# A change to a kernel

A Trainium2 kernel in raw Bass for eight cores. Each change is traced through the code before it is run; then its result is given, and at the end why.

## The inputs

From the reference program:

~~~python
D_MODEL = 1024
BATCH = 8
SEQ = 4096
DEPTH = 2
D_MIX = D_MODEL
D_FOURIER = D_MIX // 2
F_GROUPS = 4
F_GROUP_DIM = D_FOURIER // F_GROUPS
D_GLA_V = D_MIX - D_FOURIER
GLA_HEADS = 4
DV_HEAD = D_GLA_V // GLA_HEADS
DK_HEAD = DV_HEAD // 2
D_GLA_K = GLA_HEADS * DK_HEAD
GATE_RANK = 16
GATE_LOGIT_NORMALIZER = 16.0
CHUNK = 64
D_FF = -(-8 * D_MODEL // (3 * 256)) * 256
EPS = 1e-6
IN_SIZES = (D_FOURIER, D_GLA_K, D_GLA_K, D_GLA_V, D_GLA_V, GATE_RANK, GATE_RANK)
IN_COLS = sum(IN_SIZES)
IN_OFFSETS = tuple(int(o) for o in np.cumsum(IN_SIZES)[:-1])
def setup_inputs(seed: int = 0) -> dict:
    key = jax.random.key(seed)
    ks = jax.random.split(key, 16)
    nrm = lambda k, shape, scale: jax.random.normal(k, shape, jnp.float32) * scale
    gain = lambda k: 1.0 + 0.02 * jax.random.normal(k, (DEPTH, D_MODEL), jnp.float32)
    return {
        "x": jax.random.normal(ks[0], (BATCH, SEQ, D_MODEL), jnp.float32),
        "norm_mix_pre": gain(ks[1]),
        "w_in": nrm(ks[2], (DEPTH, D_MODEL, IN_COLS), D_MODEL ** -0.5),
        "w_alpha_fwd": nrm(ks[3], (DEPTH, GATE_RANK, D_GLA_K), GATE_RANK ** -0.5),
        "b_alpha_fwd": nrm(ks[4], (DEPTH, D_GLA_K), 0.1),
        "w_alpha_bwd": nrm(ks[5], (DEPTH, GATE_RANK, D_GLA_K), GATE_RANK ** -0.5),
        "b_alpha_bwd": nrm(ks[6], (DEPTH, D_GLA_K), 0.1),
        "gla_out_norm": 1.0 + 0.02 * jax.random.normal(ks[7], (DEPTH, DV_HEAD), jnp.float32),
        "w_out": nrm(ks[8], (DEPTH, D_MIX, D_MODEL), D_MIX ** -0.5),
        "norm_mix_post": gain(ks[9]),
        "norm_ffn_pre": gain(ks[10]),
        "w_ffn_gate": nrm(ks[11], (DEPTH, D_MODEL, D_FF), D_MODEL ** -0.5),
        "w_ffn_up": nrm(ks[12], (DEPTH, D_MODEL, D_FF), D_MODEL ** -0.5),
        "w_ffn_down": nrm(ks[13], (DEPTH, D_FF, D_MODEL), D_FF ** -0.5),
        "norm_ffn_post": gain(ks[14]),
    }
~~~

## The kernel

This version passes the check below. Parts that the changes do not touch are left out, as marked.

~~~python
import numpy as np
import ml_dtypes
import concourse.bass as bass
import concourse.mybir as mybir
from concourse.bass_utils import run_bass_kernel_spmd
F32 = mybir.dt.float32
BF16 = mybir.dt.bfloat16
AF = mybir.ActivationFunctionType
ALU = mybir.AluOpType
S = 4096
D = 1024
NT = S // 128
DFF = 2816
NF = DFF // 128
INC = 2080
EPS = 1e-6
DEPTH = 2
ARENA_COLS = 52736
FOLD = [(hf, j) for hf in range(2) for j in range(4)]
# ... lines 20 to 26 stand in the diff
        "square": (6, 9, 12, 15), "norm": (7, 10, 13, 16), "gate": (8, 11, 14, 17), "back": (9, 12, 15, 18)}
TURN, TAIL = 12, 33
DFT_AT = (0, 1, 3, 4, 6, 7, 9, 10, 12, 14, 15, 17, 18, 20, 21, 23, 24)
FOLD_AT = (26, 26, 27, 27, 28, 28, 30, 30)
FOLD_BANK = (0, 1, 2, 4, 5, 6, 0, 1)
SLOT = (0, 2, 1, 3)
class Sig:
    def __init__(self, nc, name, plan, step=1):
        self.name, self.step, self.n = name, step, 0
        self.sem = nc.alloc_semaphore(name)
        self.table = {}
        self.plan = plan.get(name)
    def __call__(self, *key):
        self.n += self.step
        self.table[key] = self.n
        return self.sem, self.step
    def at(self, *key):
        return self.step if self.plan is None else self.plan[key]
class Waits:
    def __init__(self, e):
        self.e, self.met = e, {}
    def wait_ge(self, sig, *key):
        v = sig.at(*key)
        if self.met.get(sig.name, 0) < v:
            self.met[sig.name] = v
            self.e.wait_ge(sig.sem, v)
def emit(nc, plan):
    sigs = {}
    def sig(name, step=1):
        sigs[name] = Sig(nc, name, plan, step)
        return sigs[name]
# ... lines 58 to 62 left out
    norm_mix_pre = dt_in("norm_mix_pre", [DEPTH, D])
    w_in = dt_in("w_in", [DEPTH, D, INC])
    w_af = dt_in("w_alpha_fwd", [DEPTH, 16, 256])
    b_af = dt_in("b_alpha_fwd", [DEPTH, 256])
    w_ab = dt_in("w_alpha_bwd", [DEPTH, 16, 256])
    b_ab = dt_in("b_alpha_bwd", [DEPTH, 256])
    gla_on = dt_in("gla_out_norm", [DEPTH, 128])
    w_out = dt_in("w_out", [DEPTH, D, D])
    norm_mix_post = dt_in("norm_mix_post", [DEPTH, D])
    norm_ffn_pre = dt_in("norm_ffn_pre", [DEPTH, D])
    w_gate = dt_in("w_ffn_gate", [DEPTH, D, DFF])
    w_up = dt_in("w_ffn_up", [DEPTH, D, DFF])
    w_down = dt_in("w_ffn_down", [DEPTH, DFF, D])
    norm_ffn_post = dt_in("norm_ffn_post", [DEPTH, D])
    c_ident = dt_in("c_ident", [128, 128], BF16)
    c_mz = dt_in("c_mz", [128, 4, 512], BF16)
    c_fw = dt_in("c_fw", [128, 4, 512], BF16)
    c_sgn = dt_in("c_sgn", [128, 1])
    c_alt = dt_in("c_alt", [128, 2], BF16)
    c_amul = dt_in("c_amul", [128, 4])
    c_dft0 = dt_in("c_dft0", [2, 1024, 512], BF16)
    c_dft1 = dt_in("c_dft1", [2, 1024, 1024], BF16)
    c_dft2 = dt_in("c_dft2", [2, 512, 512], BF16)
    c_tri = dt_in("c_tri", [2, 128, 128], BF16)
    y_out = nc.dram_tensor("y", [S, D], F32, kind="ExternalOutput").ap()
    def scratch(name, shape, dt):
        return nc.dram_tensor(name, shape, dt, kind="Internal").ap()
    xb_d = scratch("xb_d", [S, D], F32)
    q_d, k_d = (scratch(n, [8, 128, 1024], BF16) for n in ("q_d", "k_d"))
# ... lines 92 to 98 stand in the diff
    class Space:
        def __init__(self, lo, hi):
            self.p, self.hi = lo, hi
        def f32(self, cols, parts=128):
            a = self.p
            self.p += cols
            assert self.p <= self.hi, (self.p, self.hi)
            return arena[0:parts, a:a + cols]
        def bf16(self, cols, parts=128):
            a = self.p
            self.p += (cols + 1) // 2
            assert self.p <= self.hi, (self.p, self.hi)
            return arena[0:parts, a:self.p].bitcast(BF16)
        def ring(self, n, cols, dt=F32, parts=128):
            return [self.f32(cols, parts) if dt == F32 else self.bf16(cols, parts) for _ in range(n)]
    R1 = 1600
    sp = Space(0, R1)
    identb = sp.bf16(128)
    nw = sp.f32(16)
    wpost = sp.f32(1024)
    wonorm = sp.f32(2)
# ... lines 120 to 136 left out
    a_hTv = [h.rearrange("p (c t) -> p c t", c=8) for h in (sp.bf16(8 * 512), a_hT1)]
# ... lines 138 to 164 left out
    hb0 = [Space(a, a + 512).bf16(1024) for a in (FW0 + 512, FW0 + 1536, FW0 + 3072, FW0 + 3584)]
# ... lines 166 to 188 left out
    wdv = sp.bf16(NF * 1024).rearrange("p (c n) -> p c n", c=NF)
# ... lines 190 to 193 left out
    guv = [b.rearrange("p (u c n) -> p u c n", u=2, c=8) for b in sp.ring(3, 2 * 8 * 256, BF16)]
    e_hTv = sp.bf16(8 * 512).rearrange("p (c t) -> p c t", c=8)
    assert sp.p == YB_END + 8192
    uTv = sp.bf16(NF * 512).rearrange("p (f t) -> p f t", f=NF)
# ... lines 198 to 205 left out
    def tok(n):
        return slice(n * 128, (n + 1) * 128)
    def ss_col(l, what, tl):
        c = l * 128 + {"a": 0, "d": 32, "e": 64, "f": 96}[what] + tl
        return ss_all[:, c:c + 1]
    s_ident, s_const = sig("ident_in", 16), sig("const_in", 16)
    s_ss0 = sig("ss_cleared")
    s_sq = sig("act_sumsq")
    s_ms2 = sig("act_lnms")
    s_rms = sig("act_rinv")
    s_hb = sig("dve_hb")
    s_phase = sig("phase_end")
    s_x = dma_sigs("x_in", 4)
    s_w = dma_sigs("w_in", 5)
    s_wpa = sig("wpre_mix_in", 16)
    s_mz = sig("mz_in", 16)
    s_wfT = sig("pe_wfT")
    s_wfT_act, s_wfT_dve = sig("act_wfT"), sig("dve_wfT")
    s_wz = sig("pe_wz")
    s_wz_act, s_wz_dve = sig("act_wz"), sig("dve_wz")
# ... lines 226 to 231 stand in the diff
    s_pA_dve = sig("dve_proj_out")
    s_bf = sig("dve_bfly")
    s_ms, s_arms = sig("pool_meansq"), sig("pool_rinv")
    s_oq, s_ok, s_ov = (dma_sigs(n + "_stored", 2) for n in ("q", "k", "v"))
    s_oa = sig("a_stored", 16)
    s_osg, s_oof = sig("sg_stored", 16), sig("of_stored", 16)
    s_m0 = sig("mat0_in", 16)
    s_m2 = sig("mat2_in", 16)
    s_m1 = dma_sigs("mat1_in", 2)
    s_fw = sig("fw_in", 16)
    s_psF = sig("pe_wofold")
    s_wp_act = sig("act_wfold")
    s_psB = sig("pe_seqdft")
    s_yB_act = sig("act_seqdft_out")
    s_yB_dve = sig("dve_seqdft_out")
    s_cG, s_wal = sig("gla_const_in", 16), sig("walpha_in", 16)
    s_w0, s_q0 = sig("dve_walpha_zero"), sig("pool_qe_zero")
    s_ld = {n: sig(n + "_in", 16) for n in ("q", "k", "v", "a")}
    s_lsg, s_lof = dma_sigs("sg_in", 2), dma_sigs("of_in", 2)
    s_pl, s_pc, s_pt, s_ps, s_pk, s_po, s_pT = (sig("pe_" + n) for n in ("logit", "cum", "kturn", "score", "kv", "o", "yturn"))
# ... lines 252 to 256 left out
    s_wd = sig("wdown_in", 16)
    s_gc = sig("gu_cast", 16)
    s_gu = dma_sigs("gu_in", 3)
# ... lines 260 to 282 left out
    def due(table, what, k, g):
        return [g * len(table[what]) + m for m, place in enumerate(table[what]) if place == k]
    def decay_bank(dr, u):
        return bank[4 if dr == 0 or u < 2 else 4 + u if u < 4 else 1 + 2 * (u % 2)]
    def buffers(dr, u):
        if dr == 1 and u >= 2:
            return bw_at, 0
        return fw_at, u // 2 % 2 if dr == 0 else 1
    def unit_before(dr, u, n):
        if dr == 1 and u < n:
            dr, u = 0, u + 16
        return (dr, u - n) if u >= n else None
    def chunk_before(dr, ch, n):
        if dr == 1 and ch < n:
            dr, ch = 0, ch + NT
        return (dr, ch - n) if ch >= n else None
    def y_bank(ch):
        return bank[3 if ch < 4 else 4 + ch % 2].bitcast(BF16)
    def rows(g, j):
        return tok((7 - g) * 4 + j)
    def pos(dr, n):
# ... lines 304 to 309 stand in the diff
        return [u for u, place in enumerate(table) if place == k]
    def wout_out(l, u):
        return s_wp_act, l, u
    def wfT_out(l, c):
        return (s_wfT_act if c % 2 else s_wfT_dve), l, c
    def fold_bank(l, c):
        return bank[c % 4 + (4 if l == 0 else 0)]
    def wfT_bank(l, c):
        return fold_bank(l, c).bitcast(BF16)[:, c // 4 * 512:c // 4 * 512 + 512]
    def wz_out(l, c):
        return (s_wz_act if c % 2 else s_wz_dve), l, c
    def seq_out(l, u):
        return (s_yB_act if u % 2 else s_yB_dve), l, u
    SEQ = [(0, 2, 0), (0, 3, 0), (0, 0, 0), (0, 1, 0), (9, 0, 0)] + [(2, c, 0) for c in range(4)] + [(1, c, h) for c in range(4) for h in range(2)]
    def seq_sign(c):
        return -1.0 if c == 0 else sgn if c == 1 else 1.0
    def seq_pieces(u):
        r, c, h = SEQ[u]
        y, sg = YTs[:, c, :], seq_sign(c)
        if r == 0:
            return [(slice(0, 512), y[:, 0:2048:4], 1.0), (slice(511, 0, -1), y[:, 2052:4096:4], sg)]
# ... lines 331 to 337 left out
    def w_in_of(bi):
        lo, hi = WBLK[bi]
        return wa if bi == 4 else winv[:, :, lo:hi]
    def x0_in(l, j):
        return (s_x[j], 0, 0) if l == 0 else (s_rx, l - 1, "f", NT - 4 + j)
    def pe_prog(e):
        w = Waits(e)
        def project(l, t, k):
# ... lines 346 to 348 left out
            pb, hTv = bank[1 + n % 3], a_hTv[t % 2]
            for c in range(8):
                if k < 4:
                    i = e.matmul(pb, lhsT=winv[:, c, 512 + k * 128:640 + k * 128], rhs=hTv[:, c, :], start=c == 0, stop=c == 7)
                elif k < 16:
                    lo = (0, 1024, 1536)[k // 4 - 1]
                    i = e.matmul(pb, lhsT=hTv[:, c, tok(k % 4)], rhs=winv[:, c, lo:lo + 512], start=c == 0, stop=c == 7)
# ... lines 356 to 358 left out
        def fold_turn(l):
            w.wait_ge(s_w[0], l)
            for c in range(8):
                for g in range(4):
                    i = e.transpose(out=wfT_bank(l, c)[:, g * 128:(g + 1) * 128], in_=winv[:, c, g * 128:(g + 1) * 128], identity=identb)
# ... lines 364 to 391 left out
        def cum(l, dr, u):
# ... lines 393 to 395 left out
            for p in range(2):
                for n in range(2):
                    i = e.matmul(decay_bank(dr, u)[:, tok(p * 2 + n)], lhsT=B.lap[u % 2][:, n * 256 + p * 128:n * 256 + p * 128 + 128], rhs=tri[dr], start=True, stop=True)
            i.then_inc(*s_pc(l, dr, u))
        def turn_k(l, dr, u):
# ... lines 401 to 403 left out
            tp = bank[4].bitcast(BF16)
            for n in range(2):
                for p in range(2):
                    i = e.transpose(out=tp[:, tok(n * 2 + p)], in_=B.ke[u % 2][:, p, tok(n)], identity=identb)
            i.then_inc(*s_pt(l, dr, u))
        def score(l, dr, ch):
# ... lines 410 to 416 left out
            for p in range(2):
                i = e.matmul(bank[5][:, p * 256:(p + 1) * 256], lhsT=B.ke[u % 2][:, p, tok(n)], rhs=B.qe[u % 2][:, p * 2 + n, :, :], start=True, stop=True)
            i.then_inc(*s_ps(l, dr, ch))
        def kv(l, dr, u):
# ... lines 421 to 426 left out
            for n in range(2):
                v = B.v[slot][:, pos(dr, u) * 2 + n, :]
                for h in range(4):
                    i = e.matmul(bank[6][(h % 2) * 64:(h % 2) * 64 + 64, tok(n * 2 + h // 2)], lhsT=B.kt[u % len(B.kt)][:, n * 256 + h * 64:n * 256 + h * 64 + 64], rhs=v[:, tok(h)], start=True, stop=True)
            i.then_inc(*s_pk(l, dr, u))
        def out(l, dr, ch):
# ... lines 433 to 444 left out
            for h in range(4):
                i = e.matmul(bank[7][:, tok(h)], lhsT=B.att[ch % 2][:, tok(h)], rhs=v[:, tok(h)], start=True, stop=ch == 0)
                if ch >= 1:
                    i = e.matmul(bank[7][:, tok(h)], lhsT=B.qe[u % 2][:, h // 2 * 2 + n, h % 2, :], rhs=state[dr][1][ch % 2][:, tok(h // 2)], start=False, stop=True)
# ... lines 449 to 454 left out
            for u in due(places, "turn", k, g):
                turn_k(l, dr, u)
            for ch in due(places, "score", k, g):
                score(l, dr, ch)
            for u in due(places, "kv", k, g):
                kv(l, dr, u)
            for ch in due(places, "out", k, g):
                out(l, dr, ch)
            for ch in due(places, "back", k, g):
                if dr == 1:
                    turn_y(l, ch)
        def turn_y(l, ch):
            w.wait_ge(s_y, l, ch)
            if 1 <= ch < 4:
                w.wait_ge(s_yg, l, ch - 1)
            elif ch >= 6:
                w.wait_ge(s_yg, l, ch - 2)
            for h in range(4):
                i = e.transpose(out=y_bank(ch)[:, tok(h)], in_=(g_y if ch >= 4 else g_y0)[:, tok(h)], identity=identb)
            i.then_inc(*s_pT(l, ch))
# ... lines 475 to 482 stand in the diff
                    if t == 0 and k % 4 == 0 and k != 4:
                        w.wait_ge(s_w[max(1, k // 4)], l)
                    if t == 0 and k == 4 and l == 0:
                        fold_turn(0)
                        fold_mul(0)
                    project(l, t, k)
                    if t > 0:
                        attend(l, 0, t - 1, k, AT17)
            def transform(u):
                w.wait_ge(s_bf, l, "y", 7)
                r, c, h = SEQ[u]
                if u >= 3:
                    w.wait_ge(*seq_out(l, u - 3))
                pb = bank[u % 3]
                cs = slice(c * 128, (c + 1) * 128)
                if r == 0:
                    w.wait_ge(s_m0, l, 1)
                    for t in range(8):
                        i = e.matmul(pb, lhsT=zq[:, t, 2, cs], rhs=m0v[0 if c >= 2 else 1][:, t, :], start=t == 0, stop=t == 7 and c != 1)
                    if c == 1:
                        for t in range(8):
                            i = e.matmul(pb, lhsT=y0n[:, t, :], rhs=m0v[0][:, t, :], start=False, stop=t == 7)
                elif r == 9:
                    for n, src in enumerate((None, 2, 3)):
                        for t in range(8):
                            lhs = y0n[:, t, :] if src is None else zq[:, t, 2, src * 128:(src + 1) * 128]
# ... lines 509 to 520 left out
            def fold_out(u):
# ... lines 522 to 534 left out
                for g in gs:
                    i = e.matmul(bank[FOLD_BANK[u]], lhsT=fw[:, g, j * 128:(j + 1) * 128], rhs=woutv[:, g, hf * 512:(hf + 1) * 512], start=g == gs[0], stop=g == gs[-1])
# ... lines 537 to 547 left out
            def outproj(g, j):
# ... lines 549 to 551 left out
                elif g > 0:
                    w.wait_ge(s_u, l, (g - 1) * NF + 20 + j)
                w.wait_ge(s_yg, l, g * 4 + 3)
                w.wait_ge(*((s_ytg, l, g) if g else (s_ytg0, l)))
                for hf in range(2):
                    hs = slice(hf * 512, (hf + 1) * 512)
                    for c in range(8):
                        src = ygv[:, c - 4, tok(j)] if c >= 4 else ytg[:, c, tok(j)]
                        i = e.matmul(bank[(j % 2) * 2 + hf], lhsT=src, rhs=woutv[:, c, hs], start=c == 0, stop=c == 7)
                i.then_inc(*s_psD(l, tl))
            def turn_h(j):
                tp = bank[(4, 5, 0, 2)[j]].bitcast(BF16)
                if j >= 2:
                    w.wait_ge(s_rt1, l, "d", j)
                w.wait_ge(s_hb, l, "e", j)
                for c in range(8):
                    i = e.transpose(out=tp[:, c * 128:(c + 1) * 128], in_=r_hb[j % 2][:, c * 128:(c + 1) * 128], identity=identb)
                i.then_inc(*s_tr(l, j))
            def down(g, j):
# ... lines 571 to 574 left out
                for hf in range(2):
                    for f in range(NF):
                        i = e.matmul(bank[b0 + hf], lhsT=uTv[:, f, j * 128:(j + 1) * 128], rhs=wdv[:, f, hf * 512:(hf + 1) * 512], start=f == 0, stop=f == NF - 1)
# ... lines 578 to 588 left out
            for g in range(8):
                w.wait_ge(s_hTe, l, g, 3)
                for f in range(NF):
                    pg, pu = bank[(f % 2) * 2], bank[1 + (f % 2) * 2]
                    n = g * NF + f
                    pr = g * NP + f // 2
                    wv, fs = guv[pr % 3], slice((f % 2) * 128, (f % 2) * 128 + 128)
                    w.wait_ge(s_gu[pr % 3], l, pr)
# ... lines 597 to 614 left out
                nxt = g + 1 < 8
                if nxt:
                    outproj(g + 1, 0)
                    outproj(g + 1, 1)
                w.wait_ge(s_u, l, g * NF + NF - 1)
                w.wait_ge(s_wd, l, NF - 1)
                down(g, 0)
                if nxt:
# ... lines 623 to 632 left out
                if not nxt and l + 1 < DEPTH:
                    fold_turn(l + 1)
                down(g, 3)
            if l + 1 < DEPTH:
# ... lines 637 to 642 left out
    def act_prog(e):
        w = Waits(e)
        def sumsq(l, what, tl, src, junk):
            col = ss_col(l, what, tl)
            e.activation(out=junk, in_=src, func=AF.Square, accum_out=col).then_inc(*s_sq(l, what, tl))
# ... lines 648 to 674 left out
        def keep_o(l, ch):
# ... lines 676 to 679 left out
            e.copy(out=ofst[:, ch % 4, :], in_=bank[7]).then_inc(*s_of(l, 0, ch))
        def square_o(l, ch):
            w.wait_ge(s_os, l, 1, ch)
            e.activation(out=bank[7], in_=os_of(ch), func=AF.Square).then_inc(*s_osq(l, ch))
# ... lines 684 to 689 left out
                if dr == 0:
                    keep_o(l, ch)
            for ch in due(places, "square", k, g):
                if dr == 1:
                    square_o(l, ch)
        e.dma_start(out=wpost, in_=norm_mix_pre[0:1, :].to_broadcast([128, 1024])).then_inc(*s_wpa(0))
        w.wait_ge(s_ss0)
        def sq_a(l, t, j):
            hb = a_hb[j] if t else hb0[j]
            if t == 0:
                w.wait_ge(*x0_in(l, j))
            else:
                w.wait_ge(s_x[j], l, t)
            if t >= 2:
                w.wait_ge(s_hT[j], l, t - 1)
            e.activation(out=hb, in_=a_xt[j] if t else xs[j], func=AF.Square, accum_out=ss_col(l, "a", t * 4 + j)).then_inc(*s_sq(l, "a", t * 4 + j))
        def put_wfT(l, c):
            w.wait_ge(s_wfT, l, 7)
            e.copy(out=wfT[:, c, :], in_=wfT_bank(l, c)).then_inc(*s_wfT_act(l, c))
        def put_wz(l, c):
            w.wait_ge(s_wz, l, c)
# ... lines 711 to 716 stand in the diff
        for l in range(DEPTH):
            e.dma_start(out=nwv[:, l, :], in_=norm_ffn_pre[l].rearrange("(c p) -> p c", p=128), allow_slow_non_contiguous=True).then_inc(*s_const("ffn", l))
            e.dma_start(out=wonorm[:, l:l + 1], in_=gla_on[l].rearrange("(p o) -> p o", o=1), allow_slow_non_contiguous=True).then_inc(*s_const(6 + l))
        w.wait_ge(s_const, 7)
        for l in range(DEPTH):
            def evict(t, k):
                n = t * 17 + k
                w.wait_ge(s_psA, l, n)
                src = bank[1 + n % 3]
                if k in (1, 3):
                    st, used, kept = ((fw_at.q, s_qe, s_oq), (fw_at.k, s_ke, s_ok))[k // 2]
                    if t >= 2:
                        w.wait_ge(used, l, 0, t * 2 - 3)
                        w.wait_ge(kept[t % 2], l, t - 2)
                    i = e.activation(out=st[t % 2][:, :, 1, :], in_=src.rearrange("p (f t) -> p f t", f=2), func=AF.Copy, scale=0.125 if k == 1 else 1.0)
                elif k < 8:
                    i = e.copy(out=zq[:, t % 2 * 4 + k - 4, SLOT[t // 2], :], in_=src)
                elif k < 12:
                    if t >= 2:
                        w.wait_ge(s_po, l, 0, t * 4 - 5)
                        w.wait_ge(s_ov[t % 2], l, t - 2)
                    i = e.copy(out=fw_at.v[t % 2][:, k - 8, :], in_=src)
                else:
                    if t > 0:
                        w.wait_ge(s_osg, l, t - 1)
                    i = e.activation(out=sgst[:, k - 12, :], in_=src, func=AF.Silu)
# ... lines 743 to 756 left out
            def fold_wout(u):
                hf, j = FOLD[u]
                w.wait_ge(s_psF, l, u // 4 * 4 + 3)
                e.copy(out=woutv[:, j, hf * 512:(hf + 1) * 512], in_=bank[FOLD_BANK[u]]).then_inc(*s_wp_act(l, u))
            for k in range(TAIL):
                for u in placed(DFT_AT, k):
                    if u % 2:
                        w.wait_ge(s_psB, l, u)
                        for cols, out, sign in seq_pieces(u):
                            i = e.activation(out=out, in_=bank[u % 3][:, cols], func=AF.Copy, scale=sign)
# ... lines 767 to 800 left out
            for g in range(8):
                for f in range(NF):
                    n = g * NF + f
# ... lines 804 to 806 left out
                    e.activation(out=r_sg[f % 2], in_=bank[(f % 2) * 2], func=AF.Silu).then_inc(*s_silu(l, n))
                    if g + 1 < 8:
                        attend(l, 1, g + 1, f, AT22)
                nxt = g + 1 < 8
                w.wait_ge(s_u, l, g * NF + NF - 1)
                if nxt:
# ... lines 813 to 817 left out
                if nxt:
# ... lines 819 to 823 left out
                ahead = not nxt and l + 1 < DEPTH
# ... lines 825 to 846 left out
    def dve_prog(e):
# ... lines 848 to 877 left out
        def keep_k(l, dr, u):
# ... lines 879 to 884 left out
            e.tensor_copy(out=B.kt[u % n], in_=bank[4].bitcast(BF16)[:, 0:512]).then_inc(*s_kt(l, dr, u))
        def mask_att(l, dr, ch):
# ... lines 887 to 892 left out
            e.tensor_tensor(out=h4(B.att[ch % 2]), in0=h4(bank[5]), in1=tri[dr].unsqueeze(1).to_broadcast([128, 4, 128]), op=ALU.mult).then_inc(*s_att(l, dr, ch))
        def advance(l, dr, ch):
# ... lines 895 to 898 left out
            kvs = bank[6][:, n * 256:(n + 1) * 256]
            if ch == 0:
                e.tensor_copy(out=U, in_=kvs).then_inc(*s_U(l, dr, ch))
            else:
                w.wait_ge(s_U, l, dr, ch - 1)
                old = dec[(ch - 1) // 2 % 4]
                for p in range(2):
                    c = p * 2 + pos(dr, ch - 1)
                    i = e.scalar_tensor_tensor(out=U[:, tok(p)], in0=U[:, tok(p)], scalar=old[:, c:c + 1], in1=kvs[:, tok(p)], op0=ALU.mult, op1=ALU.add)
                i.then_inc(*s_U(l, dr, ch))
            if ch + 1 < NT:
# ... lines 910 to 912 left out
                for p in range(2):
                    c = p * 2 + n
                    i = e.tensor_scalar(out=prev[(ch + 1) % 2][:, tok(p)], in0=U[:, tok(p)], scalar1=dec[u % 4][:, c:c + 1], scalar2=None, op0=ALU.mult)
                i.then_inc(*s_prev(l, dr, ch + 1))
        def sum_o(l, ch):
# ... lines 918 to 927 left out
            e.tensor_tensor(out=os_of(ch), in0=bank[7], in1=o, op=ALU.add).then_inc(*s_os(l, 1, ch))
        def reduce_o(l, ch):
# ... lines 930 to 932 left out
            e.reduce_sum(out=g_ss[ch % 2], in_=h4(bank[7]), axis=mybir.AxisListType.X).then_inc(*s_red(l, ch))
        def gate_o(l, ch):
# ... lines 935 to 944 left out
            for h in range(4):
                i = e.scalar_tensor_tensor(out=y[:, tok(h)], in0=os_of(ch)[:, tok(h)], scalar=g_ss[ch % 2][:, h:h + 1], in1=sg[:, tok(h)], op0=ALU.mult, op1=ALU.mult)
            i.then_inc(*s_y(l, ch))
        def keep_y(l, ch):
# ... lines 949 to 951 left out
            e.tensor_scalar(out=ygv[:, :, tok(tile_of(1, ch))], in0=h4(y_bank(ch)[:, 0:512]), scalar1=wonorm[:, l:l + 1], scalar2=None, op0=ALU.mult).then_inc(*s_yg(l, ch))
# ... lines 953 to 959 left out
            for ch in due(places, "state", k, g):
                advance(l, dr, ch)
            if dr == 1:
                for ch in due(places, "out", k, g):
                    sum_o(l, ch)
                for ch in due(places, "norm", k, g):
                    reduce_o(l, ch)
                for ch in due(places, "gate", k, g):
                    gate_o(l, ch)
                for ch in due(places, "back", k, g):
                    keep_y(l, ch)
        def norm_a(l, t, j):
            tl = t * 4 + j
            w.wait_ge(s_arms, l, tl)
            w.wait_ge(s_wpa, l)
            e.scalar_tensor_tensor(out=a_hb[j] if t else hb0[j], in0=a_xt[j] if t else xs[j], scalar=ss_col(l, "a", tl), in1=wpost, op0=ALU.mult, op1=ALU.mult).then_inc(*s_hb(l, "a", tl))
        def put_wfT(l, c):
            w.wait_ge(s_wfT, l, 7)
            e.tensor_copy(out=wfT[:, c, :], in_=wfT_bank(l, c)).then_inc(*s_wfT_dve(l, c))
        def put_wz(l, c):
            w.wait_ge(s_wz, l, c)
# ... lines 981 to 986 stand in the diff
                w.wait_ge(s_psA, l, n)
                src = bank[1 + n % 3]
                if k in (0, 2):
                    st, used, kept = ((fw_at.q, s_qe, s_oq), (fw_at.k, s_ke, s_ok))[k // 2]
                    if t >= 2:
                        w.wait_ge(used, l, 0, t * 2 - 3)
                        w.wait_ge(kept[t % 2], l, t - 2)
                    i = e.tensor_scalar(out=st[t % 2][:, :, 0, :], in0=src.rearrange("p (f t) -> p f t", f=2), scalar1=0.125 if k == 0 else 1.0, scalar2=None, op0=ALU.mult)
                elif k < 8:
                    i = e.tensor_copy(out=zq[:, t % 2 * 4 + k - 4, SLOT[t // 2], :], in_=src)
                elif k < 12:
                    if t >= 2:
                        w.wait_ge(s_po, l, 0, t * 4 - 5)
                        w.wait_ge(s_ov[t % 2], l, t - 2)
                    i = e.tensor_copy(out=fw_at.v[t % 2][:, k - 8, :], in_=src)
                else:
                    if t >= 2:
                        w.wait_ge(s_pl, l, 0, t * 2 - 3)
                    if t >= 1:
                        w.wait_ge(s_oa, l, t - 1)
                    w.wait_ge(s_const, 7)
                    e.tensor_scalar(out=fw_at.a[t % 2], in0=src, scalar1=amul[:, 0:1], scalar2=amul[:, 1:2], op0=ALU.mult, op1=ALU.add)
                    i = e.tensor_scalar(out=ab, in0=src, scalar1=amul[:, 2:3], scalar2=amul[:, 3:4], op0=ALU.mult, op1=ALU.add)
# ... lines 1010 to 1046 left out
            w.wait_ge(s_hb, l, "a", 3)
# ... lines 1048 to 1067 left out
            for k in range(TAIL):
                for u in placed(DFT_AT, k):
                    if u % 2 == 0:
                        w.wait_ge(s_psB, l, u)
                        if SEQ[u][0] == 9:
                            e.memset(YTs[:, 0, 2048:2049], 0.0)
                            i = e.tensor_copy(out=YTs[:, 1:4, 2048], in_=bank[u % 3][:, 0:3])
                        else:
                            for cols, out, sign in seq_pieces(u):
                                i = e.tensor_scalar(out=out, in0=bank[u % 3][:, cols], scalar1=sign, scalar2=None, op0=ALU.mult)
# ... lines 1078 to 1089 left out
            def norm_x(g, j):
# ... lines 1091 to 1094 left out
                e.tensor_scalar(out=r_hb[j % 2], in0=xs[tl % 7], scalar1=col, scalar2=None, op0=ALU.mult).then_inc(*s_hb(l, "e", tl))
            def put_h(g, j):
                place = e_hTv[:, :, tok(j)]
                if g == 0:
# ... lines 1099 to 1101 left out
                    turned = bank[(4, 5, 0, 2)[j]].bitcast(BF16).rearrange("p (c t) -> p c t", c=8)
# ... lines 1103 to 1122 left out
            for g in range(8):
                for f in range(NF):
                    n = g * NF + f
# ... lines 1126 to 1129 left out
                    e.tensor_tensor(out=uTv[:, f, :], in0=bank[1 + (f % 2) * 2], in1=r_sg[f % 2], op=ALU.mult).then_inc(*s_u(l, n))
                    if g + 1 < 8:
                        attend(l, 1, g + 1, f, AT22)
                nxt = g + 1 < 8
                if nxt:
# ... lines 1135 to 1139 left out
                if nxt:
# ... lines 1141 to 1147 left out
                if nxt:
                    put_h(g + 1, 2)
                    put_h(g + 1, 3)
                ahead = not nxt and l + 1 < DEPTH
# ... lines 1152 to 1171 left out
    def pool_prog(e):
# ... lines 1173 to 1178 left out
            got(w, l, dr, u // 2, "k")
            w.wait_ge(s_Ek, l, dr, u)
            old = unit_before(dr, u, 2)
            if old:
                w.wait_ge(s_pt, l, *old)
                w.wait_ge(s_ps, l, old[0], old[1] * 2 + 1)
            k, Ek = B.k[slot][:, pos(dr, u), :, :], B.Ek[u % len(B.Ek)].rearrange("p (g t) -> p g t", g=2)
            e.tensor_tensor(out=B.ke[u % 2], in0=k, in1=Ek, op=ALU.mult).then_inc(*s_ke(l, dr, u))
        def power_o(l, ch):
            ss = g_ss[ch % 2]
            w.wait_ge(s_red, l, ch)
            e.tensor_scalar(out=ss, in0=ss, scalar1=1.0 / 128, scalar2=EPS, op0=ALU.mult, op1=ALU.add).then_inc(*s_oms(l, ch))
            w.wait_ge(s_oms, l, ch)
            e.tensor_tensor(out=ss, in0=ss, in1=mhalf.to_broadcast([128, 4]), op=ALU.pow).then_inc(*s_rs(l, ch))
        def load_walpha(l, dr):
            w.wait_ge(s_w0, l, dr)
            for i in range(4):
                e.dma_start(out=wal[dr][i * 32 + dr * 16:i * 32 + dr * 16 + 16, :], in_=(w_af, w_ab)[dr][l]).then_inc(*s_wal(l, dr, i))
            row = (112, 96)[dr]
            e.dma_start(out=wal[dr][row:row + 1, :], in_=(b_af, b_ab)[dr][l:l + 1, :]).then_inc(*s_wal(l, dr, "bias"))
        def zero_q(l, dr):
# ... lines 1200 to 1212 stand in the diff
            col = ss_col(l, "a", tl)
            w.wait_ge(s_sq, l, "a", tl)
# ... lines 1215 to 1223 stand in the diff
            zero_q(l, 0)
            for t in range(8):
                if t > 0:
                    scale_k(l, 0, t * 2 - 2)
                if t < 7:
                    for k in range(4):
                        w.wait_ge(*proj_out(l, t * 17 + k))
                    e.dma_start(out=q_d[t].rearrange("p (f g t) -> p f g t", f=2, g=2), in_=fw_at.q[t % 2]).then_inc(*s_oq[t % 2](l, t))
                    e.dma_start(out=k_d[t].rearrange("p (f g t) -> p f g t", f=2, g=2), in_=fw_at.k[t % 2]).then_inc(*s_ok[t % 2](l, t))
                if t + 1 < 8:
                    for j in range(4):
                        power_a(l, t + 1, j)
                if t > 0:
                    scale_k(l, 0, t * 2 - 1)
                if t < 7:
                    for k in range(8, 12):
                        w.wait_ge(*proj_out(l, t * 17 + k))
                    e.dma_start(out=v_d[t].rearrange("p (j n) -> p j n", j=4), in_=fw_at.v[t % 2]).then_inc(*s_ov[t % 2](l, t))
                    w.wait_ge(*proj_out(l, t * 17 + 15))
                    e.dma_start(out=sg_d[t].rearrange("p (j n) -> p j n", j=4), in_=sgst).then_inc(*s_osg(l, t))
                    w.wait_ge(*proj_out(l, t * 17 + 16))
                    e.dma_start(out=a_d[t], in_=ab).then_inc(*s_oa(l, t))
# ... lines 1246 to 1253 stand in the diff
            e.dma_start(out=wpost, in_=norm_mix_post[l:l + 1, :].to_broadcast([128, 1024])).then_inc(*s_wpd(l))
            scale_k(l, 0, 14)
# ... lines 1256 to 1261 stand in the diff
                        scale_k(l, 1, u)
                    for ch in due(AT17, "norm", k - TURN, 0):
                        power_o(l, ch)
            for t in (5, 6):
                for sg in (s_oq, s_ok, s_ov):
                    w.wait_ge(sg[t % 2], l, t)
# ... lines 1268 to 1274 stand in the diff
            def load_x(g, j):
                tl = g * 4 + j
                if tl >= 7:
                    w.wait_ge(s_xo[tl % 7], l, tl - 7)
                e.dma_start(out=xs[tl % 7], in_=x_src[rows(g, j), :]).then_inc(*s_xd[tl % 7](l, tl))
            def store_x(g, j):
                tl = g * 4 + j
                w.wait_ge(s_rx, l, "f", tl)
                e.dma_start(out=x_fin[rows(g, j), :], in_=xs[tl % 7]).then_inc(*s_xo[tl % 7](l, tl))
            for j in range(4):
                load_x(0, j)
            scale_k(l, 1, 2)
            scale_k(l, 1, 3)
            w.wait_ge(s_psD, l, 3)
            for c in range(NF):
                e.dma_start(out=wdv[:, c, :], in_=w_down[l, c * 128:(c + 1) * 128, :]).then_inc(*s_wd(l, c))
            for g in range(8):
                nxt = g + 1 < 8
                if nxt:
                    w.wait_ge(s_psD, l, g * 4 + 3)
# ... lines 1295 to 1300 stand in the diff
                if ahead:
                    load_w_in(l + 1)
                store_x(g, 0)
                if nxt:
                    load_x(g + 1, 3)
                store_x(g, 1)
                if ahead:
                    power_a(l + 1, 0, 0)
                if g + 2 < 8:
                    scale_k(l, 1, g * 2 + 4)
                    scale_k(l, 1, g * 2 + 5)
                store_x(g, 2)
                if ahead:
                    power_a(l + 1, 0, 1)
                store_x(g, 3)
                if ahead:
                    power_a(l + 1, 0, 2)
                    power_a(l + 1, 0, 3)
            for tl in range(NT - 7, NT):
                w.wait_ge(s_xo[tl % 7], l, tl)
            w.wait_ge(s_wd, l, NF - 1)
            phase_end(e, w, "pool", l, "D")
    def sp_prog(e):
        w = Waits(e)
        def turn_x(l, t):
            for j in range(4):
                w.wait_ge(s_hb, l, "a", t * 4 + j)
                if t >= 2:
                    w.wait_ge(s_psA, l, (t - 2) * 17 + 16)
                e.dma_start_transpose(out=a_hTv[t % 2][:, :, tok(j)], in_=a_hb[j] if t else hb0[j]).then_inc(*s_hT[j](l, t))
        e.dma_start(out=identb, in_=c_ident).then_inc(*s_ident())
# ... lines 1332 to 1338 stand in the diff
            x_src, x_fin = x_of(l)
            def load_x(t):
                for j in range(4):
                    tl = t * 4 + j
                    if t >= 2:
                        w.wait_ge(s_hb, l, "a", tl - 4)
                    e.dma_start(out=a_xt[j], in_=x_src[tok(tl), :]).then_inc(*s_x[j](l, t))
            for t in range(8):
                if t + 1 < 8:
                    load_x(t + 1)
                if t + 1 < 8:
                    turn_x(l, t + 1)
                if t == 1:
                    w.wait_ge(*wz_out(l, 6))
                    w.wait_ge(*wz_out(l, 7))
                    w.wait_ge(s_hb, l, "a", 3)
                    for ab in range(2):
                        e.dma_start(out=m0v[ab], in_=c_dft0[ab].rearrange("(t p) k -> p t k", p=128)).then_inc(*s_m0(l, ab))
            def load_aqk(g):
                if g > 0:
                    w.wait_ge(s_pl, l, 1, g * 2 - 1)
                    w.wait_ge(s_qe, l, 1, g * 2 - 1)
                    w.wait_ge(s_ke, l, 1, g * 2 - 1)
                e.dma_start(out=bw_at.a[0], in_=a_d[7 - g]).then_inc(*s_ld["a"](l, g))
                e.dma_start(out=bw_at.k[0], in_=k_d[7 - g].rearrange("p (f g t) -> p f g t", f=2, g=2)).then_inc(*s_ld["k"](l, g))
                e.dma_start(out=bw_at.q[0], in_=q_d[7 - g].rearrange("p (f g t) -> p f g t", f=2, g=2)).then_inc(*s_ld["q"](l, g))
            def load_v(g):
                if g > 0:
                    w.wait_ge(s_po, l, 1, g * 4 - 1)
# ... lines 1368 to 1391 left out
            for c in range(4):
                store_spectrum(c)
            e.dma_start(out=ytg, in_=YTs[:, :, 3584:4096]).then_inc(*s_ytg0(l))
            phase_end(e, w, "sp", l, "B")
            load_aqk(1)
            e.dma_start(out=wpost_f, in_=norm_ffn_post[l:l + 1, :].to_broadcast([128, 1024])).then_inc(*s_wpf(l))
            w.wait_ge(s_gc, l, 7, 1)
            w.wait_ge(s_yts, l, 3)
            w.wait_ge(s_ytg0, l)
            for pr in range(8 * NP):
                g, n = pr // NP, pr % NP
                if n == 3 and g + 1 < 8:
                    load_v(g + 1)
                    for ch in (g * 4 + 4, g * 4 + 5):
                        load_of(ch)
                        load_sg(ch)
                if n == 4 and g + 2 < 8:
                    load_aqk(g + 2)
                if n in (7, 8) and g + 1 < 8:
                    load_of(g * 4 + n - 1)
                if n in (8, 10) and g + 1 < 8:
# ... lines 1413 to 1419 stand in the diff
                        w.wait_ge(s_up, l, g * NF - 1)
                        e.dma_start_transpose(out=e_hTv[:, :, tok(j)], in_=r_hb[j % 2]).then_inc(*s_ht[j](l, g))
            if l + 1 < DEPTH:
                w.wait_ge(s_psD, l, NT - 1)
                e.dma_start(out=mz, in_=c_mz).then_inc(*s_mz(l + 1))
                w.wait_ge(s_rt1, l, "d", NT - 1)
                e.dma_start(out=wpost, in_=norm_mix_pre[l + 1:l + 2, :].to_broadcast([128, 1024])).then_inc(*s_wpa(l + 1))
                turn_x(l + 1, 0)
            phase_end(e, w, "sp", l, "D")
    with nc.Block() as block:
        block.tensor(pe_prog)
        block.scalar(act_prog)
        block.vector(dve_prog)
        block.gpsimd(pool_prog)
        block.sync(sp_prog)
    return {n: s.table for n, s in sigs.items()}
def build_program():
    plan = emit(bass.Bass("TRN2", target_bir_lowering=False), {})
    nc = bass.Bass("TRN2", target_bir_lowering=False)
    emit(nc, plan)
    return nc
# ... lines 1441 to 1496 left out
~~~

## The check

Each version is built for the chip and then run in the instruction-level simulator with its race detector on. The run must end, and the outputs must be finite and agree with the reference within bounds. A version can fail by a data race, a semaphore race, a deadlock, NaN or inf, wrong values, a read of memory that it has not written, or a refusal by the build. The simulator fills memory that was never written with NaN and refuses most reads of bytes that still belong to an earlier tile.

## Change 1, to the kernel above

~~~diff
--- before.py
+++ after.py
@@ -20,7 +20,6 @@
 FOLD_G = [(0, 1, 2), (0, 1, 2, 3), (0, 1), (2, 3)]
 WBLK = [(0, 512), (512, 1024), (1024, 1536), (1536, 2048), (2048, 2080)]
 NP = NF // 2
-GU_CAST = [[(i // 2, i % 2) for i in range(16) if t == min(i // 2, 6 - (15 - i) // 3)] for t in range(8)]
 AT17 = {"logit": (0, 6), "cum": (2, 8), "turn": (5, 11), "kv": (7, 13), "state": (7, 9, 13, 15), "score": (5, 7, 11, 13), "out": (8, 10, 14, 16),
         "square": (8, 10, 14, 16), "norm": (9, 11, 15, 17), "gate": (10, 12, 16, 18), "back": (11, 13, 17, 20)}
 AT22 = {"logit": (), "cum": (), "turn": (2, 6), "kv": (4, 8), "state": (4, 6, 9, 12), "score": (2, 4, 7, 10), "out": (5, 8, 11, 14),
@@ -92,7 +91,7 @@
     v_d, sg_d, of_d = (scratch(n, [8, 128, 2048], BF16) for n in ("v_d", "sg_d", "of_d"))
     a_d = scratch("a_d", [8, 128, 512], BF16)
     yt_d = scratch("yt_d", [4, 128, S], BF16)
-    gu_d = scratch("gu_d", [NP, 128, 2, 8, 256], BF16)
+    gu_d = [scratch(n, [NP, 128, 2, 8, 256], BF16) for n in ("gu0_d", "gu1_d")]
     arena = nc.alloc_sbuf_tensor("arena", [128, ARENA_COLS], F32)
     psum = nc.alloc_psum_tensor("psum", [128, 4096], F32)
     bank = [psum[:, b * 512:(b + 1) * 512] for b in range(8)]
@@ -226,6 +225,7 @@
     s_yb0 = sig("pool_yb_zero")
     s_tr = sig("pe_tr")
     s_hT = dma_sigs("x_turned", 4)
+    s_tr0, s_h0d, s_h0a = sig("pe_first_turned"), sig("dve_first_hT"), sig("act_first_hT")
     s_ht, s_hTe = dma_sigs("h_turned", 4), sig("dve_hT")
     s_psA = sig("pe_proj")
     s_pA_act = sig("act_proj_out")
@@ -304,6 +304,8 @@
         return n % 2 if dr == 0 else 1 - n % 2
     def tile_of(dr, ch):
         return pos(dr, ch // 2) * 2 + pos(dr, ch)
+    def first_turned(j):
+        return bank[4 + j].bitcast(BF16).rearrange("p (c t) -> p c t", c=8)
     def os_of(ch):
         return g_os[ch % 2] if ch >= 4 else bf_g[ch % 2]
     def placed(table, k):
@@ -475,8 +477,17 @@
         w.wait_ge(s_ident)
         for l in range(DEPTH):
             for t in range(8):
-                for j in range(4):
-                    w.wait_ge(s_hT[j], l, t)
+                if l == 0 and t == 0:
+                    for j in range(4):
+                        w.wait_ge(s_hb, 0, "a", j)
+                        for c in range(8):
+                            i = e.transpose(out=bank[4 + j].bitcast(BF16)[:, c * 128:(c + 1) * 128], in_=hb0[j][:, c * 128:(c + 1) * 128], identity=identb)
+                        i.then_inc(*s_tr0(j))
+                    w.wait_ge(s_h0d, 2)
+                    w.wait_ge(s_h0a, 3)
+                else:
+                    for j in range(4):
+                        w.wait_ge(s_hT[j], l, t)
                 if t == 1:
                     w.wait_ge(s_const, 7)
                 for k in range(17):
@@ -711,6 +722,9 @@
             e.copy(out=winv[:, c, 0:512], in_=fold_bank(l, c)).then_inc(*s_wz_act(l, c))
         for j in range(4):
             sq_a(0, 0, j)
+        for j in (1, 3):
+            w.wait_ge(s_tr0, j)
+            e.copy(out=a_hTv[0][:, :, tok(j)], in_=first_turned(j)).then_inc(*s_h0a(j))
         e.dma_start(out=sgn, in_=c_sgn).then_inc(*s_const("sgn"))
         e.dma_start(out=alt, in_=c_alt).then_inc(*s_const("alt"))
         e.dma_start(out=amul, in_=c_amul).then_inc(*s_const("amul"))
@@ -981,6 +995,9 @@
             e.tensor_copy(out=winv[:, c, 0:512], in_=fold_bank(l, c)).then_inc(*s_wz_dve(l, c))
         for j in range(4):
             norm_a(0, 0, j)
+            if j % 2:
+                w.wait_ge(s_tr0, j - 1)
+                e.tensor_copy(out=a_hTv[0][:, :, tok(j - 1)], in_=first_turned(j - 1)).then_inc(*s_h0d(j - 1))
         for l in range(DEPTH):
             def evict(t, k):
                 n = t * 17 + k
@@ -1200,13 +1217,11 @@
             for b in range(2):
                 i = e.memset((fw_at, bw_at)[dr].qe[b], 0.0)
             i.then_inc(*s_q0(l, dr))
-        def load_w_in(l):
+        def load_w_in(l, blocks=range(5)):
             if l > 0:
                 w.wait_ge(s_up, l - 1, 8 * NF - 1)
-            for n, bi in enumerate((1, 0, 2, 3, 4) if l == 0 else range(5)):
+            for bi in blocks:
                 lo, hi = WBLK[bi]
-                if l == 0 and n == 1:
-                    w.wait_ge(s_x[3], 0, 0)
                 e.dma_start(out=w_in_of(bi), in_=w_in[l, :, lo:hi].rearrange("(c p) n -> p c n", p=128)).then_inc(*s_w[bi](l))
         def power_a(l, t, j):
             tl = t * 4 + j
@@ -1215,9 +1230,15 @@
             e.tensor_scalar(out=col, in0=col, scalar1=1.0 / D, scalar2=EPS, op0=ALU.mult, op1=ALU.add).then_inc(*s_ms(l, tl))
             w.wait_ge(s_ms, l, tl)
             e.tensor_tensor(out=col, in0=col, in1=mhalf, op=ALU.pow).then_inc(*s_arms(l, tl))
-        load_w_in(0)
+        def cast_gu(l, c):
+            for n, src in enumerate((w_gate, w_up)):
+                e.dma_start(out=gu_d[l][:, :, n, c, :].rearrange("f p n -> p f n"), in_=src[l, c * 128:(c + 1) * 128, :].rearrange("p (f n) -> p f n", f=NP)).then_inc(*s_gc(l, c, n))
+        load_w_in(0, (1,))
+        w.wait_ge(s_x[1], 0, 0)
+        load_w_in(0, (0,))
         for j in range(4):
             power_a(0, 0, j)
+        load_w_in(0, (2, 3, 4))
         for l in range(DEPTH):
             e.memset(y0n, 0.0).then_inc(*s_yb0(l))
             load_walpha(l, 0)
@@ -1246,8 +1267,8 @@
                 if t > 0:
                     w.wait_ge(s_of, l, 0, t * 4 - 1)
                     e.dma_start(out=of_d[t - 1].rearrange("p (j n) -> p j n", j=4), in_=ofst).then_inc(*s_oof(l, t - 1))
-                for c, n in GU_CAST[t]:
-                    e.dma_start(out=gu_d[:, :, n, c, :].rearrange("f p n -> p f n"), in_=(w_gate, w_up)[n][l, c * 128:(c + 1) * 128, :].rearrange("p (f n) -> p f n", f=NP)).then_inc(*s_gc(l, c, n))
+                if l == 0 and t > 0:
+                    cast_gu(0, t - 1)
             load_walpha(l, 1)
             e.dma_start(out=fw, in_=c_fw).then_inc(*s_fw(l))
             w.wait_ge(s_hb, l, "a", NT - 1)
@@ -1256,6 +1277,8 @@
             w.wait_ge(s_psB, l, 3)
             e.dma_start(out=woutv, in_=w_out[l].rearrange("(c p) n -> p c n", p=128)).then_inc(*s_wo(l))
             scale_k(l, 0, 15)
+            if l == 0:
+                cast_gu(0, 7)
             for k in range(TAIL):
                 if k >= TURN:
                     for u in due(AT17, "cum", k - TURN, 0):
@@ -1268,7 +1291,6 @@
             w.wait_ge(s_oa, l, 6)
             w.wait_ge(s_osg, l, 6)
             w.wait_ge(s_oof, l, 6)
-            w.wait_ge(s_gc, l, 7, 1)
             phase_end(e, w, "pool", l, "B")
             zero_q(l, 1)
             x_src, x_fin = x_of(l)
@@ -1295,6 +1317,11 @@
                     e.dma_start(out=ytg, in_=yt_d[:, :, (6 - g) * 512:(7 - g) * 512].rearrange("c p s -> p c s")).then_inc(*s_ytg(l, g + 1))
                     for j in range(3):
                         load_x(g + 1, j)
+                if l + 1 < DEPTH:
+                    if g == 0:
+                        w.wait_ge(s_wd, l, NF - 1)
+                    cast_gu(l + 1, g)
+                if nxt:
                     for ch in range(g * 4 + 4, g * 4 + 8):
                         power_o(l, ch)
                 ahead = not nxt and l + 1 < DEPTH
@@ -1332,7 +1359,6 @@
         for j in range(4):
             e.dma_start(out=xs[j], in_=x_in[tok(j), :]).then_inc(*s_x[j](0, 0))
         e.dma_start(out=mz, in_=c_mz).then_inc(*s_mz(0))
-        turn_x(0, 0)
         for dr in range(2):
             e.dma_start(out=tri[dr], in_=c_tri[dr]).then_inc(*s_cG(dr))
         for l in range(DEPTH):
@@ -1413,7 +1439,7 @@
                     load_sg(g * 4 + 2 + n // 2)
                 if pr >= 3:
                     w.wait_ge(s_up, l, (pr - 3) * 2 + 1)
-                e.dma_start(out=guv[pr % 3], in_=gu_d[pr % NP]).then_inc(*s_gu[pr % 3](l, pr))
+                e.dma_start(out=guv[pr % 3], in_=gu_d[l][pr % NP]).then_inc(*s_gu[pr % 3](l, pr))
                 if n == 2 and g > 0:
                     for j in range(4):
                         w.wait_ge(s_hb, l, "e", g * 4 + j)
~~~

### Trace

**1. Hunks, in order.**
- `GU_CAST` is removed.
- `gu_d` becomes two DRAM scratches, one per layer.
- `s_tr0`, `s_h0d`, `s_h0a` are new engine signals, and `first_turned(j)` is bf16 bank 4+j.
- PE: for l=0, t=0, 32 transposes of `hb0` go into banks 4-7 in place of the wait on `s_hT`.
- ACT and DVE: copies of tiles 1,3 and 0,2 go into `a_hTv[0]`.
- Pool: `load_w_in` takes blocks, in the order 1, 0, power, then 2,3,4. The new `cast_gu` counts on `s_gc`.
- Pool, phase A: casts for layer 0 at t=1..7, then c=7 in phase B. The wait on `s_gc` before `phase_end` B is dropped.
- Pool, phase D of layer 0: `cast_gu(1, g)` for g=0..7, with a wait on `s_wd` at g=0.
- SP: `turn_x(0, 0)` is removed, and the weight stream reads `gu_d[l]`.

**2. First turn: counts and cycles.** PE waits `s_hb(0,"a",j)`, issues 8 transposes into bank 4+j, and increments `s_tr0` to j+1.
- DVE runs norm 0, norm 1, waits `s_tr0`≥1, copies tile 0; then norm 2, norm 3, waits ≥3, copies tile 2. `s_h0d` ends at 2.
- ACT runs four squares, then waits ≥2 and ≥4. `s_h0a` ends at 2.
- PE waits `s_h0d, 2` and `s_h0a, 3`, the last keys, both of value 2.

Can this lock? Norm 1 needs Pool's `power_a(0,0,1)`, which needs square 1. All ACT squares precede ACT's first wait on `s_tr0`. Pool's wait on `s_x[1]` is met by an SP load at the head of SP's queue. PE's transpose 0 needs only norm 0 and `identb`. There is no cycle.

**3. Banks 4-7.** `fold_turn(0)` at k=4 writes `fold_bank(0,c)`, which is bank c%4+4, the same four banks. Could it meet the ACT or DVE reads? PE has passed both `s_h0d` and `s_h0a` before k=0, so those reads are done. Each of banks 4..7 has one reader, and that reader waits for the bank's own `s_tr0` count. Projections at t=0 use banks 1-3. The eight 128-column bf16 pieces take 1024×2 = 2048 bytes, exactly one bank. The Trainium skill's PSUM page says a transpose writes its input dtype uncast, and here each unit-step run is even and word-aligned. A matmul later in those banks opens with `start`, so its flags are its own.

**4. hb0 and a_hTv[0] afterwards.** `hb0` lies in the FW0 area. The printed evictions into `fw_at` wait `s_psA`, which PE raises after its transposes in program order, so the reads of `hb0` are finished. `zero_q(0,0)` starts with no wait in its printed body; it had no link to the old DMA read either, so no ordering is lost there. `turn_x(0,2)` overwrites `a_hTv[0]` only after `s_psA(0,16)`; PE had waited for both copies before that. The new copies read PSUM and write SBUF as bf16, legal for both engines.

**5. Waits lost with `turn_x(0,0)`.** SP no longer waits for `s_hb(0,"a",0..3)` before loading `tri` and `a_xt` for t=1. The allocations of `a_xt` and `tri` are in lines left out, so an overlap cannot be shown. Missing key: does anyone ask for `s_hT[j]` at (0,0)? `sq_a` asks for t-1 with t≥2, so 1 or more, and PE's else branch asks for t≥1 at l=0. No printed line asks for the absent key.

**6. Weight blocks.** Blocks 2,3,4 are issued after the four powers. PE waits `s_w[1]` at k=0, `s_w[0]` in `fold_turn`, and `s_w[2..4]` at k=8,12,16. All five are issued once for layer 0. `load_w_in(l + 1)` uses the default `range(5)`. Complete.

**7. gu_d contents.** Layer 0: c=0..6 at t=1..7, c=7 in phase B; 16 DMAs. Layer 1: g=0..7 gives c=0..7; 16 DMAs. Each increment is 16, so `s_gc(0,7,1)` is 256 and `s_gc(1,7,1)` is 512. fp32 to bf16 casts stay on gpsimd, where a casting DMA belongs. Separate buffers mean layer 1 writes never touch what layer 0 streams.

**8. Who orders the increments of `s_gc`?** SP, after `phase_end` B, does `load_aqk(1)`, loads `wpost_f`, then `w.wait_ge(s_gc, l, 7, 1)`, a wait for 256. Is 256 reachable only through the sixteen casts of layer 0? Before the change Pool itself waited for 256 at the end of phase B, and layer 1's casts came a layer later. Both facts are gone.

Pool's path to `cast_gu(1,0)`:
- `phase_end` B, which SP passes before its wait on `s_gc`;
- `scale_k(0,1,2)` and `(0,1,3)`, which need `load_aqk(1)`, also issued before SP's wait;
- `s_psD(0,3)`: PE's `outproj(0, j)` waits `s_yg(l,3)` and `s_ytg0`, not the streamed gate weights;
- `load_x(1, 0..2)`, tl=4..6, below 7, so no wait;
- `s_wd(l, NF - 1)`, the down-projection loads only.

No printed wait in that chain follows SP's wait for 256, nor any other wait on layer 0's casts. So the increments 257..288, of `cast_gu(1, 0)`, can be issued before SP has passed its wait for 256.

**9. Does the `s_wd` wait close it?** The w_down loads are later on Pool's queue than the layer 0 casts. The skill's DMA page says that a completion increment lands after every earlier write of that SDMA engine, and that SWDGE posts from all 16 engines. By that account, 22 full counts on `s_wd` imply that the earlier casts have landed on the chip. The same page tells authors to use the completion semaphore for order and warns about two in-flight DMAs sharing one semaphore. `s_wd` is a different semaphore, so a detector that takes order from waits perhaps learns nothing from it about `s_gc`. The kernel's own structure is strict here: `s_oq`, `s_ok`, `s_ov` are pairs on the same Pool queue, needless if queue position counted as order. The chip's behaviour speaks for a pass, the semaphore rule against it.

**10. Remaining places.** Pool's `power_o` for the next group now stands after the casts; from other engines it needs `s_red` only. At g=7 `cast_gu(1,7)` precedes `load_w_in(1)`; the two do not depend on each other. Layer 1's SP wait for 512 has no later increments behind it.

**11. Weighing.** The first turn, the banks and the buffers close. What stays open is `s_gc`: SP's wait for 256 has no printed semaphore order before layer 1's increments, because Pool's own wait was removed. A meeting of that wait by mixed increments would also let `gu_d[0]` be read early, but the semaphore fault is met first. The forecast is a semaphore race, with a pass possible if same-queue completion order is credited.

Verdict before the run: it fails with a semaphore race (chance of passing: 38 in 100).

### Result

The version failed with a semaphore race.

~~~text
SemaphoreRace: Activation (I-17411) waits for semaphore $108 x_in0 >= 16, which can be met by SP (I-28016) (incremented it to 16) and also by SP (I-28023) (incremented it to 32): on hardware the wait may pass after either.
~~~

## Trying a fix

The message says that Activation's wait `x_in0 >= 16`, in `sq_a(0, 0, 0)`, can be met by SP's load of `xs[0]` (to 16) or its load of `a_xt[0]` for t=1 (to 32). `load_x(1)` waits for nothing, since its wait starts at `t >= 2`. The deleted `turn_x(0, 0)` waited for `s_hb`; that chain runs back through `s_arms` and `s_sq` to the squares' waits. SP needs `s_hb(0, "a", 3)`, which covers all four tiles and Pool's new wait on `s_x[1]`. The deleted call's place also restores the old order for `tri`. The same slip stands in `s_gc`: layer 1's casts follow neither SP's wait for 256 nor a wait on layer 0's casts. Pool waits for 256 before `cast_gu(1, 0)`.

~~~diff
--- before.py
+++ after.py
@@ -1320,4 +1320,5 @@
                 if l + 1 < DEPTH:
                     if g == 0:
+                        w.wait_ge(s_gc, l, 7, 1)
                         w.wait_ge(s_wd, l, NF - 1)
                     cast_gu(l + 1, g)
@@ -1360,4 +1361,5 @@
             e.dma_start(out=xs[j], in_=x_in[tok(j), :]).then_inc(*s_x[j](0, 0))
         e.dma_start(out=mz, in_=c_mz).then_inc(*s_mz(0))
+        w.wait_ge(s_hb, 0, "a", 3)
         for dr in range(2):
             e.dma_start(out=tri[dr], in_=c_tri[dr]).then_inc(*s_cG(dr))
~~~

SP's second loads now follow every wait for 16 on the four `s_x` semaphores. The four norms need only earlier SP loads, including `identb`, so the new wait closes no cycle. Pool's wait for 256 depends only on casts already on its own queue and puts layer 1's increments behind the counted ones. No count changes. What remains is a fault in left-out lines, perhaps an order around `s_hT` or `hb0` that the old first turn supplied. Chance of passing: 80 in 100.

The patched version passed the check.

The run confirms the order on `x_in0`; the version was not run on a chip. The patch cures that fault but adds order: all of `load_x(1)` and `tri` wait for tile 3's norm. "The same slip stands in `s_gc`" is too strong: layer 1's casts already wait on `s_wd` for loads queued behind layer 0's casts, whose increments land in order on each engine. No run tested the added wait on `s_gc` alone.

## Why change 1 failed

The rule behind the check's message is that a wait for a count is unsafe when a later increment is ordered neither after that wait nor after the increments it counted. The `s_hb` waits inside `turn_x(0, 0)` had held SP's second loads on `s_x` behind the waits for 16.

A chip can be harmed (not run). The Trainium skill's DMA page says early engine completions of a second DMA can fill a shared semaphore's count. `sq_a` could then read incomplete `xs[0]`.

The trace in hindsight. The outcome was right by a wrong cause: the trace blamed `s_gc`, while the message names `x_in0`. Step 5 came nearest: its remark that SP no longer waits for `s_hb` is true, but it asked only about memory overlap and the absent `s_hT` key, never about `s_x`. It also rested on left-out lines.

Step 2: "met by an SP load at the head of SP's queue" is incomplete, as `load_x(1)` can meet it too. Step 11: "The first turn, the banks and the buffers close" is false, since the removed turn left 16 and 32 unordered.

Step 9: the detector "learns nothing from it about `s_gc`" was a guess. The failing run did not report `s_gc`, and the patched version added a wait there, so neither run bears out step 8's race or step 11's "What stays open is `s_gc`". For the chip, the DMA page's strongly ordered increments speak against it: full counts on `s_wd` put layer 0's casts first.

To carry over. When a change removes a block from an engine's queue, list its waits and check, for each signal incremented on both sides of it, that the later increment is still ordered after every wait for the earlier count, or after the increments which that wait counts.
